# A change to a kernel

A Trainium2 kernel in raw Bass. Each change is traced through the code before it is run; then its result is given, and at the end why.

## The inputs

From the reference program:

~~~python
D_MODEL = 1024
BATCH = 1
SEQ = 2048
DEPTH = 2
HEAD_DIM = 64
NORM_EPS = 1e-6
GM_HEADS = 4
GM_WIDTH = GM_HEADS * HEAD_DIM
GM_CHUNK = 128
GLA_HEADS = 4
GLA_DV = HEAD_DIM
GLA_DK = HEAD_DIM // 2
GLA_WIDTH = GLA_HEADS * GLA_DV
GLA_KEY_WIDTH = GLA_HEADS * GLA_DK
GLA_GATE_RANK = 16
GLA_TAU = 16.0
GLA_CHUNK = 16
SWA_Q_HEADS = 8
SWA_KV_HEADS = 2
SWA_GROUP = SWA_Q_HEADS // SWA_KV_HEADS
SWA_WIDTH = SWA_Q_HEADS * HEAD_DIM
SWA_KV_WIDTH = SWA_KV_HEADS * HEAD_DIM
SWA_WINDOW = 128
SWA_BLOCK = 128
ROPE_THETA = 10000.0
D_MIX = GM_WIDTH + GLA_WIDTH + SWA_WIDTH
IN_SPLITS = (GM_WIDTH, GM_WIDTH, GM_WIDTH,
             GLA_KEY_WIDTH, GLA_KEY_WIDTH, GLA_WIDTH,
             GLA_GATE_RANK, GLA_WIDTH,
             SWA_WIDTH, SWA_KV_WIDTH, SWA_KV_WIDTH, SWA_WIDTH)
D_IN = 3 * GM_WIDTH + 2 * GLA_KEY_WIDTH + 2 * GLA_WIDTH + GLA_GATE_RANK + 2 * SWA_WIDTH + 2 * SWA_KV_WIDTH
kernel_name = "hybrid_sgu_gla_swa_sink_block"
_drawn_inputs = setup_inputs
def setup_inputs(seed: int = 0) -> dict:
    key = jax.random.key(seed)
    ks = jax.random.split(key, 16)
    f32 = jnp.float32
    x = jax.random.normal(ks[0], (BATCH, SEQ, D_MODEL), f32)
    positions = jnp.broadcast_to(jnp.arange(SEQ, dtype=jnp.int32)[None, :], (BATCH, SEQ))
    pre_g = 1.0 + 0.1 * jax.random.normal(ks[1], (DEPTH, D_MODEL), f32)
    w_in = jax.random.normal(ks[2], (DEPTH, D_MODEL, D_IN), f32) * (D_MODEL ** -0.5)
    gm_ln_g = 1.0 + 0.1 * jax.random.normal(ks[3], (DEPTH, GM_WIDTH), f32)
    gm_ln_b = 0.02 * jax.random.normal(ks[4], (DEPTH, GM_WIDTH), f32)
    gm_ws = jax.random.normal(ks[5], (DEPTH, GM_HEADS, GM_CHUNK, GM_CHUNK), f32) * (GM_CHUNK ** -0.5)
    gm_bs = 1.0 + 0.1 * jax.random.normal(ks[6], (DEPTH, GM_HEADS, GM_CHUNK), f32)
    gla_wg2 = jax.random.normal(ks[7], (DEPTH, GLA_GATE_RANK, GLA_KEY_WIDTH), f32) * (GLA_GATE_RANK ** -0.5)
    gla_bg = 0.1 * jax.random.normal(ks[8], (DEPTH, GLA_KEY_WIDTH), f32)
    gla_norm_g = 1.0 + 0.1 * jax.random.normal(ks[9], (DEPTH, GLA_DV), f32)
    swa_sinks = 0.5 * jax.random.normal(ks[10], (DEPTH, SWA_Q_HEADS), f32)
    w_out = jax.random.normal(ks[11], (DEPTH, D_MIX, D_MODEL), f32) * (D_MIX ** -0.5)
    post_g = 1.0 + 0.1 * jax.random.normal(ks[12], (DEPTH, D_MODEL), f32)
    return {"x": x, "positions": positions, "pre_g": pre_g, "w_in": w_in,
            "gm_ln_g": gm_ln_g, "gm_ln_b": gm_ln_b, "gm_ws": gm_ws, "gm_bs": gm_bs,
            "gla_wg2": gla_wg2, "gla_bg": gla_bg, "gla_norm_g": gla_norm_g,
            "swa_sinks": swa_sinks, "w_out": w_out, "post_g": post_g}
def setup_inputs(seed=0):
    import zlib
    import numpy as np
    out = dict(_drawn_inputs(seed))
    spreads = {}
    factors = {'gm_ln_b': 6.582, 'swa_sinks': 8.0}
    for name, (base, spread) in spreads.items():
        noise = np.random.default_rng([zlib.crc32(name.encode()), seed]).standard_normal(out[name].shape)
        drawn = base * np.exp(spread * noise) if base else spread * noise
        out[name] = __import__('jax').numpy.asarray(drawn.astype(out[name].dtype))
    for name, factor in factors.items():
        out[name] = (out[name] * factor).astype(out[name].dtype)
    return out
~~~

## The kernel

This version passes the check below. Parts that the changes do not touch are left out, as marked.

~~~python
from contextlib import ExitStack
import numpy as np
import concourse.bass as bass
from concourse import mybir
F32 = mybir.dt.float32
F16 = mybir.dt.float16
I32 = mybir.dt.int32
U32 = mybir.dt.uint32
ALU = mybir.AluOpType
ACT = mybir.ActivationFunctionType
AX = mybir.AxisListType
ABSMAX = bass.bass_isa.ReduceOp.max
P = 128
D_MODEL, SEQ, DEPTH = 1024, 2048, 2
NT = SEQ // P
KC = D_MODEL // P
HEAD = 64
EPS = 1e-6
GM, GLA, SWA = 256, 256, 512
GH, GK = 4, 32
GATE_TAU = 16.0
NSUB, SUB = 4, 32
ROPE_THETA = 10000.0
C_U, C_V, C_Z = 0, 256, 512
C_GQ, C_GK, C_GV, C_GL, C_GZ = 768, 896, 1024, 1280, 1296
C_SQ, C_SK, C_SV, C_SZ = 1552, 2064, 2192, 2320
D_IN = 2832
RANK = C_GZ - C_GL
N_CHUNK = 6
CH = D_IN // N_CHUNK
WG = CH // 2
N_WIN = D_IN // WG
OG = 256
N_WOUT = D_MODEL // OG
RAW_W = max(WG, OG)
H_SCALE = 2.0 ** 10
TOP = 2.0 ** 14
NEG = -1.0e30
TINY = 1.0e-30
EXP_BITS = 0x7F800000
ROUND = 12582912.0
TWO_PI_HI, TWO_PI_LO = 6.28125, 0.0019353071795864769
PI_SAFE = 3.1415925
class Stage:
    def __init__(self, sem, steps):
        self.sem = sem
        self.steps = steps.split()
        assert len(set(self.steps)) == len(self.steps)
    def count(self, n, step):
        return n * len(self.steps) + (self.steps.index(step) + 1)
def wait(engine, stage, n, step):
    if isinstance(n, int) and n < 0:
        return
    engine.wait_ge(stage.sem, stage.count(n, step))
def hybrid_trunk(nc, x, positions, pre_g, w_in, gm_ln_g, gm_ln_b, gm_ws, gm_bs, gla_wg2, gla_bg,
                 gla_norm_g, swa_sinks, w_out, post_g, inv_freq, out):
    with ExitStack() as ctx:
        def sb(name, shape, dt=F32):
            return ctx.enter_context(nc.sbuf_tensor(name, shape, dt))
        def bank(name):
            return ctx.enter_context(nc.psum_tensor(name, [P, 512], F32))
        def sem(name):
            return ctx.enter_context(nc.semaphore(name))
        rope_dram = nc.dram_tensor("rope_tables", (NT, P, HEAD), F32, kind="Internal").ap()
        columns = sb("columns", [P, 200])
        used = [0]
        def col(n, *shape):
            at = used[0]
            used[0] += n
            ap = columns[:, at:at + n]
            return ap if not shape else ap.rearrange("p (a b) -> p a b", a=shape[0])
# ... lines 72 to 78 left out
        gmax = col(2)
        wpow = col(2)
        wscale = col(2 * KC, 2)
        unscale_in = col(N_WIN)
        unscale_out = col(N_WOUT)
        preg = col(KC)
# ... lines 85 to 98 left out
        one = col(1)
# ... lines 100 to 156 left out
        PJ = [bank("PJ0"), bank("PJ1")]
        TR = [bank("TR0"), bank("TR1")]
        SC = [bank("SC0"), bank("SC1")]
        MX = bank("MX")
        GL = bank("GL")
# ... lines 162 to 167 left out
        def halves(ap, n):
            return ap.rearrange("p (n e d) -> p n e d", n=n, e=2)
# ... lines 170 to 174 left out
        x_loaded = sem("x_loaded")
        rope_loaded = sem("rope_loaded")
        rope_stored = sem("rope_stored")
        res_loaded = sem("res_loaded")
        out_stored = sem("out_stored")
        const_ready = sem("const_ready")
        pos_loaded = sem("pos_loaded")
        table_v = sem("rope_table_vector_steps")
        table_a = sem("rope_table_sines")
        layer_state = sem("layer_state_cleared")
        gmw_t = sem("gm_weights_transposed")
        gmw_ready = sem("gm_weights_ready")
        preg_ready = sem("preg_ready")
        NB = N_WIN + N_WOUT
        v_m = Stage(sem("v_m"), "kmax gmul bmax")
        v_w = Stage(sem("v_w"), "guard bits recip scale unscale mult lo")
        a_w = Stage(sem("a_w"), "hi")
        p_w = Stage(sem("p_w"), "all")
        t_x = Stage(sem("t_x"), "x0 x1")
        a_x = Stage(sem("a_x"), "scale hi0 hi1")
        v_x = Stage(sem("v_x"), "stats aggr msq eps lo0 lo1")
        p_x = Stage(sem("p_x"), "pow")
        t_a = Stage(sem("t_a"), "c0 c1 c2 c3 c4 c5")
        a_a = Stage(sem("a_a"), "c0 c1 c2 c3 c4 c5")
        t_b = Stage(sem("t_b"), "gla gm logit ropeq ropek sc0 at kd sc1 o u pt0a pt0b pv0 pt1a pt1b pv1")
        a_b = Stage(sem("a_b"), "qk low gv vv silu_a silu_b silu_c abs exp ln qT kT kref qref decay kdec kdn"
                                " exp0 sq exp1 sink pt0 pt1 yscale")
        v_l = Stage(sem("v_l"), "stats aggr eps norm gain bias")
        p_l = Stage(sem("p_l"), "pow")
        v_b = Stage(sem("v_b"), "xc xs rq1 rq2 rk1 rk2 gate_u gate_g"
                                " min la cum refs refn sv ya kref qref qbd dlast qdec kdec am"
                                " mask0 max0 neg0 negm0 mask1 max1 neg1 negm1 sinkd um state ored oeps o1 yb"
                                " pt0 pt1 den recip att yc ymax yguard ybits yrecip yscale yun")
        p_b = Stage(sem("p_b"), "o_pow kcopy vcopy")
        t_c = Stage(sem("t_c"), "y0 y1 out0 out1")
        a_c = Stage(sem("a_c"), "hi0 hi1 ev0 ev1")
        v_c = Stage(sem("v_c"), "lo0 lo1 fac stats aggr msq eps post add")
        p_c = Stage(sem("p_c"), "pow")
        N_PARAMS = 7
        def layer_of(n, layer):
            return n // NT if isinstance(n, int) else layer
# ... lines 216 to 228 left out
        SPLIT_LAST = {1: [0], 2: [1], 3: [2, 3], 4: [4], 5: [5]}
        SPLIT_FIRST = {1: [6], 2: [7], 3: [8, 9], 4: [10], 5: [11]}
        SPLIT_SECOND = {3: [12], 4: [13], 5: [14], 6: [15]}
        def blocks_at(n, hook):
            if not isinstance(n, int):
                return []
            layer, i = divmod(n, NT)
            if i == NT - 1 and layer + 1 < DEPTH:
                return [(layer + 1, b) for b in SPLIT_LAST.get(hook, [])]
            if i == 0 and 0 < layer < DEPTH:
                return [(layer, b) for b in SPLIT_FIRST.get(hook, [])]
            if i == 1 and layer < DEPTH:
                return [(layer, b) for b in SPLIT_SECOND.get(hook, [])]
            return []
        def before_aggregate(dve):
            dve.memset(unused[:], 0.0)
        block = ctx.enter_context(nc.Block())
        @block.sync
        def _(sp):
            def rows(t):
                return bass.ts(t, P)
            x_rows = x
            sp.dma_start(s_buf[:, 512:528].bitcast(I32), positions.rearrange("b (t p) -> p (b t)", p=P),
                         allow_slow_non_contiguous=True).then_inc(pos_loaded, 16)
            sp.dma_start(s_buf[:, 528:560], inv_freq.broadcast_to([P, HEAD // 2])).then_inc(pos_loaded, 16)
            sp.wait_ge(table_a, 2)
            sp.dma_start(rope_dram.rearrange("t p c -> p t c"),
                         pt[:].rearrange("p (t c) -> p t c", t=NT)).then_inc(rope_stored, 16)
            sp.wait_ge(rope_stored, 16)
            def load_block(layer, b):
                n = layer * NB + b
                wait(sp, v_w, n - 2, "lo")
                wait(sp, a_w, n - 2, "hi")
                w, src = ((WG, w_in[layer][:, b * WG:(b + 1) * WG]) if b < N_WIN else
                          (OG, w_out[layer][:, (b - N_WIN) * OG:(b - N_WIN + 1) * OG]))
                sp.dma_start(raw[:, n % 2, :, 0:w],
                             src.rearrange("(k p) c -> p k c", p=P)).then_inc(raw_loaded[n % 2], 16)
            def load_x(n, layer):
                wait(sp, t_x, n - 1, "x1")
                layer = layer_of(n, layer)
                t = n - layer * NT
                if layer:
                    sp.wait_ge(out_stored, 16 * (t + 1))
                sp.dma_start(xt[:], (out if layer else x_rows)[rows(t), :]).then_inc(x_loaded, 16)
            def load_preg(layer):
                wait(sp, v_w, layer * NB - 1, "mult")
                sp.dma_start(preg[:], pre_g[layer].rearrange("(k p) -> p k", p=P),
                             allow_slow_non_contiguous=True).then_inc(preg_loaded, 16)
            def load_params(layer):
# ... lines 278 to 280 left out
                wait(sp, t_b, n, "logit")
                sp.dma_start(ln_g[:], gm_ln_g[layer:layer + 1].broadcast_to([P, GM])).then_inc(params, 16)
                sp.dma_start(ln_b[:], gm_ln_b[layer:layer + 1].broadcast_to([P, GM])).then_inc(params, 16)
                sp.dma_start(gm_bias[:], gm_bs[layer].rearrange("h t -> t h"),
                             allow_slow_non_contiguous=True).then_inc(params, 16)
                sp.dma_start(wg2[:], gla_wg2[layer]).then_inc(params, 16)
                sp.dma_start(gate_b[:], gla_bg[layer].rearrange("(c o) -> c o", o=1),
                             allow_slow_non_contiguous=True).then_inc(params, 16)
                sp.dma_start(norm_g[:], gla_norm_g[layer:layer + 1].broadcast_to([P, HEAD])).then_inc(params, 16)
                sp.dma_start(sinks[:], swa_sinks[layer:layer + 1].broadcast_to([P, 8])).then_inc(params, 16)
            def load_gm_weights(layer):
                wait(sp, v_b, layer * NT - 1, "state")
                sp.dma_start(q_bd[:].rearrange("p (h c) -> p h c", h=GH),
                             gm_ws[layer].rearrange("h t c -> t h c")).then_inc(gmw_loaded, 16)
            def load_postg(layer):
                wait(sp, v_c, layer * NT - 1, "post")
                sp.dma_start(postg[:], post_g[layer:layer + 1].broadcast_to([P, D_MODEL])).then_inc(postg_loaded, 16)
            def iteration(n, layer, a, b, c, x):
                i = n % NT if isinstance(n, int) else None
                if x:
                    load_x(n + 1, layer)
                if b:
                    j = n - 1
                    t = j - layer_of(j, layer) * NT
                    wait(sp, v_b, j - 1, "xs")
                    sp.dma_start(rope[:], rope_dram[t] if isinstance(t, int) else
                                 rope_dram[bass.ds(t, 1)].rearrange("o p c -> (o p) c")).then_inc(rope_loaded, 16)
                if c:
                    k = n - 2
                    lk = layer_of(k, layer)
                    k_rows = rows(k - lk * NT)
                    wait(sp, v_c, k - 1, "add")
                    sp.dma_start(res[:], (out if lk else x_rows)[k_rows, :]).then_inc(res_loaded, 16)
                new_layer = i == NT - 1 and layer + 1 < DEPTH
                if new_layer:
                    load_preg(layer + 1)
                    load_block(layer + 1, 0)
                    load_block(layer + 1, 1)
                def blocks(*hooks):
                    for hook in hooks:
                        for l, blk in blocks_at(n, hook):
                            if blk + 2 < NB:
                                load_block(l, blk + 2)
                blocks(1, 2)
                if c:
                    wait(sp, v_c, k, "add")
                    sp.dma_start(out[k_rows, :], ot[:]).then_inc(out_stored, 16)
                if i == 0 and layer and n < NT * DEPTH:
                    load_params(layer)
                if i == 1 and layer and n < NT * DEPTH:
                    load_postg(layer)
                blocks(3)
                if i == 0 and layer and n < NT * DEPTH:
                    load_gm_weights(layer)
                blocks(4, 5, 6)
            load_preg(0)
            load_x(0, 0)
            load_block(0, 0)
            load_block(0, 1)
            load_params(0)
            load_gm_weights(0)
            load_postg(0)
            for b in range(2, N_WIN + 2):
                load_block(0, b)
            run_pipeline(sp, iteration)
            sp.wait_ge(out_stored, 16 * NT * DEPTH)
        @block.tensor
        def _(pe):
            pe.wait_ge(const_ready, 1)
            def transpose_x(n):
                wait(pe, a_x, n, "scale")
                for half in range(2):
                    for q in range(4):
                        k = 4 * half + q
                        mm = pe.transpose(TR[half][:, q * P:(q + 1) * P], xt[:, k * P:(k + 1) * P], ident[:])
                    mm.then_inc(t_x.sem, 1)
            def chunk(n, c):
                if c == 0:
                    wait(pe, a_x, n, "hi1")
                    wait(pe, v_x, n, "lo1")
                for k in range(KC):
                    for part, (h, w) in enumerate(((h_hi, w_hi), (h_hi, w_lo), (h_lo, w_hi))):
                        mm = pe.matmul(PJ[c % 2][:, 0:CH], h[:, k, :], w[:, k, c * CH:(c + 1) * CH],
                                       start=(k == 0 and part == 0), stop=(k == KC - 1 and part == 2))
                mm.then_inc(t_a.sem, 1)
            def out_half(n, half):
                for k in range(KC):
                    for part, (h, w) in enumerate(((y_hi, wo_hi), (y_hi, wo_lo), (y_lo, wo_hi))):
                        mm = pe.matmul(PJ[half][:, :], h[:, k, :], w[:, k, half * 512:(half + 1) * 512],
                                       start=(k == 0 and part == 0), stop=(k == KC - 1 and part == 2))
                mm.then_inc(t_c.sem, 1)
            def scores(half):
                for r in range(2 * half, 2 * half + 2):
                    for g in range(2):
                        rows = slice(g * HEAD, (g + 1) * HEAD)
                        mm = pe.matmul(SC[g][:, (r % 2) * 2 * P:(r % 2 + 1) * 2 * P], qT[rows, r, :], kT[rows, :, :],
                                       start=True, stop=True)
                mm.then_inc(t_b.sem, 1)
            def prob_transposes(half):
                for g in range(2):
                    for c in range(4):
                        r, blk = 2 * half + c // 2, c % 2
                        mm = pe.transpose(TR[g][:, c * P:(c + 1) * P], s4[:, g, r, blk * P:(blk + 1) * P], ident[:])
                    mm.then_inc(t_b.sem, 1)
            def attend(half):
                for g in range(2):
                    for r2 in range(2):
                        head = 4 * g + 2 * half + r2
                        for blk in range(2):
                            mm = pe.matmul(GL[:, head * HEAD:(head + 1) * HEAD], pt4[:, g, 2 * r2 + blk, :],
                                           vv[:, blk, g * HEAD:(g + 1) * HEAD], start=(blk == 0), stop=(blk == 1))
                mm.then_inc(t_b.sem, 1)
            transpose_x(0)
            def iteration(n, layer, a, b, c, x):
                    j, k = n - 1, n - 2
                    i = n % NT if isinstance(n, int) else None
                    def wait_block(blk):
                        if i == 0:
                            wait(pe, a_w, layer * NB + blk, "hi")
                            wait(pe, v_w, layer * NB + blk, "lo")
                    def wait_out_block(blk):
                        if isinstance(k, int) and k % NT == 0:
                            wait(pe, a_w, k // NT * NB + blk, "hi")
                            wait(pe, v_w, k // NT * NB + blk, "lo")
                    if i == 1 and a:
                        pe.wait_ge(gmw_loaded, 16 * (layer + 1))
                        wait(pe, v_x, n, "lo1")
                        wait(pe, a_x, n, "hi1")
                        for h in range(GH):
                            mm = pe.transpose(TR[0][:, h * P:(h + 1) * P], q_bd[:, h * P:(h + 1) * P], ident[:])
                        mm.then_inc(gmw_t, 1)
                        pe.wait_ge(gmw_ready, layer + 1)
                    if b:
                        wait(pe, a_a, j, "c5")
                        wait(pe, v_x, j + 1 if a else j, "lo0")
                        wait(pe, a_x, j + 1 if a else j, "hi0")
                        pe.transpose(TR[0][:, 0:P], pj[:, C_GQ:C_GQ + P], ident[:])
                        pe.transpose(TR[0][:, P:2 * P], pj[:, C_GK:C_GK + P], ident[:])
                        pe.transpose(TR[0][0:RANK, 2 * P:3 * P], pj[:, C_GL:C_GL + RANK], ident[:]).then_inc(t_b.sem, 1)
# ... lines 420 to 424 left out
                    if c:
                        wait(pe, a_b, k, "yscale")
                        if a:
                            wait(pe, v_x, n, "lo1")
                            wait(pe, a_x, n, "hi1")
                        if not b:
                            wait(pe, v_b, k, "pt1")
# ... lines 432 to 459 left out
                    if b:
                        wait(pe, v_b, j, "rk2")
                        if c:
                            wait(pe, a_c, k, "hi0")
                            wait(pe, v_c, k, "lo0")
                        for r in range(4):
                            mm = pe.transpose(TR[1][:, r * P:(r + 1) * P], roped[:, r * P:(r + 1) * P], ident[:])
                        mm.then_inc(t_b.sem, 1)
                        if c:
                            wait(pe, a_c, k, "hi1")
                            wait(pe, v_c, k, "lo1")
                        pe.transpose(TR[0][:, 0:P], roped[:, 512:640], ident[:]).then_inc(t_b.sem, 1)
                    if c:
                        wait(pe, a_c, k, "hi1")
                        wait(pe, v_c, k, "lo1")
                        wait(pe, a_c, k - 1, "ev0")
                        if a:
                            wait(pe, a_a, n, "c0")
                        wait_out_block(N_WIN + 1)
                        out_half(k, 0)
                    if b:
# ... lines 481 to 485 left out
                    if c:
                        wait(pe, a_c, k - 1, "ev1")
                        if a:
                            wait(pe, a_a, n, "c1")
                        wait_out_block(N_WIN + 3)
                        out_half(k, 1)
                    if b:
# ... lines 493 to 565 left out
        def _(act):
# ... lines 567 to 572 left out
            def x_scale(n):
                wait(act, p_x, n, "pow")
                act.activation(xt[:], xt[:], copy, scale=x_r[:, 0:1]).then_inc(a_x.sem, 1)
            def x_hi(n):
                wait(act, t_a, n - 1, "c5")
                for half in range(2):
                    wait(act, t_x, n, f"x{half}")
                    act.activation(h_hi[:, 4 * half:4 * half + 4, :], TR[half][:].rearrange("p (k t) -> p k t", k=4),
                                   copy).then_inc(a_x.sem, 1)
            def split_hi(layer, b):
                n = layer * NB + b
                wait(act, v_w, n, "mult")
                if b < N_WIN:
                    wait(act, t_a, layer * NT - 1, f"c{b // 2}")
                else:
                    wait(act, t_c, layer * NT - 1, "out1")
                w, dst = (WG, w_hi[:, :, b * WG:(b + 1) * WG]) if b < N_WIN else \
                         (OG, wo_hi[:, :, (b - N_WIN) * OG:(b - N_WIN + 1) * OG])
                for k in range(KC):
                    mm = act.activation(dst[:, k, :], raw[:, n % 2, k, 0:w], copy, scale=wscale[:, n % 2, k:k + 1])
                mm.then_inc(a_w.sem, 1)
            x_scale(0)
            x_hi(0)
            for blk in range(N_WIN):
                split_hi(0, blk)
            def iteration(n, layer, a, b, c, x):
                    j, k = n - 1, n - 2
                    def splits(hook):
                        for l, blk in blocks_at(n, hook):
                            split_hi(l, blk)
                    def evac(chunk):
                        wait(act, t_a, n, f"c{chunk}")
                        for g in range(2 * chunk, 2 * chunk + 2):
                            mm = act.activation(pj[:, g * WG:(g + 1) * WG], PJ[chunk % 2][:, (g % 2) * WG:(g % 2 + 1) * WG],
                                                copy, scale=unscale_in[:, g:g + 1])
                        mm.then_inc(a_a.sem, 1)
                    def probs(half):
                        wait(act, v_b, j, f"negm{half}")
                        for g in range(2):
                            for r in range(2 * half, 2 * half + 2):
                                head = 4 * g + r
                                mm = act.activation(s4[:, g, r, :], s4[:, g, r, :], ACT.Exp,
                                                    bias=neg_max[:, head:head + 1],
                                                    accum_out=row_sum[:, head:head + 1])
                        mm.then_inc(a_b.sem, 1)
# ... lines 618 to 646 left out
                    if b:
# ... lines 648 to 651 left out
                        wait(act, a_b, j, "abs")
                        act.activation(gate_a[:], gate_a[:], ACT.Exp, scale=-1.0).then_inc(a_b.sem, 1)
                        wait(act, a_b, j, "exp")
                        act.activation(gate_a[:], gate_a[:], ACT.Ln, bias=one[:, 0:1]).then_inc(a_b.sem, 1)
                    if a:
                        evac(1)
                    if b:
                        wait(act, t_b, j, "ropeq")
                        wait(act, t_b, j - 1, "sc1")
                        act.activation(qT[:], TR[1][:].rearrange("p (r t) -> p r t", r=4), copy,
                                       scale=float(HEAD) ** -0.5).then_inc(a_b.sem, 1)
                        wait(act, t_b, j, "ropek")
                        wait(act, p_b, j - 1, "kcopy")
                        act.activation(kT[:, 1, :], TR[0][:, 0:P], copy).then_inc(a_b.sem, 1)
                    splits(1)
                    if b:
# ... lines 668 to 680 left out
                        wait(act, v_b, j - 1, "state")
                        act.activation(decay[:], cum[:], ACT.Exp, scale=1.0 / GATE_TAU).then_inc(a_b.sem, 1)
                        wait(act, t_b, j - 1, "kd")
                        act.activation(k_dec[:], cum[:], ACT.Exp, scale=-1.0 / GATE_TAU,
# ... lines 685 to 735 left out
                    if b:
                        wait(act, v_b, j, "yscale")
                        act.activation(y[:], y[:], copy, scale=y_scale[:, 0:1]).then_inc(a_b.sem, 1)
                    splits(6)
            run_pipeline(act, iteration)
        @block.vector
        def _(dve):
            tsteps = [0]
            def table(ins):
                tsteps[0] += 1
                ins.then_inc(table_v, 1)
                dve.wait_ge(table_v, tsteps[0])
            dve.wait_ge(pos_loaded, 32)
# ... lines 749 to 765 left out
            def x_stats_of(n):
                dve.wait_ge(x_loaded, 16 * (n + 1))
                for h in range(2):
                    ins = dve.bn_stats(x_stats[:, h, :], xt[:, h * 512:(h + 1) * 512])
                ins.then_inc(v_x.sem, 1)
                wait(dve, v_x, n, "stats")
                before_aggregate(dve)
                dve.bn_aggr(x_mv[:], x_stats[:]).then_inc(v_x.sem, 1)
                wait(dve, v_x, n, "aggr")
                dve.scalar_tensor_tensor(x_mv[:, 1:2], x_mv[:, 0:1], x_mv[:, 0:1], x_mv[:, 1:2],
                                         ALU.mult, ALU.add).then_inc(v_x.sem, 1)
                wait(dve, v_x, n, "msq")
                wait(dve, a_x, n - 1, "scale")
                dve.tensor_scalar(x_mv[:, 0:1], x_mv[:, 1:2], EPS, H_SCALE ** -2, ALU.add, ALU.mult).then_inc(v_x.sem, 1)
            def x_lo(n):
                wait(dve, t_a, n - 1, "c5")
                for half in range(2):
                    wait(dve, a_x, n, f"hi{half}")
                    dve.tensor_tensor(h_lo[:, 4 * half:4 * half + 4, :], TR[half][:].rearrange("p (k t) -> p k t", k=4),
                                      h_hi[:, 4 * half:4 * half + 4, :], ALU.subtract).then_inc(v_x.sem, 1)
            def split_max(layer, b):
                n = layer * NB + b
                w = WG if b < N_WIN else OG
                dve.wait_ge(raw_loaded[n % 2], 16 * (n // 2 + 1))
                wait(dve, v_m, n - 1, "bmax")
                dve.tensor_reduce(kmax[:], raw[:, n % 2, :, 0:w], AX.X, ALU.max,
                                  apply_absolute_value=True).then_inc(v_m.sem, 1)
                wait(dve, v_m, n, "kmax")
                if b < N_WIN:
                    dve.tensor_tensor(kmax[:], kmax[:], preg_abs[:], ALU.mult).then_inc(v_m.sem, 1)
                else:
                    dve.tensor_copy(kmax[:, 0:1], kmax[:, 0:1]).then_inc(v_m.sem, 1)
                wait(dve, v_m, n, "gmul")
                wait(dve, p_w, n - 2, "all")
                dve.tensor_reduce(bmax[:, n % 2:n % 2 + 1], kmax[:], AX.X, ALU.max).then_inc(v_m.sem, 1)
            def split_lo(layer, b):
                n = layer * NB + b
                wait(dve, v_w, n - 1, "lo")
                half = wpow[:, 0:1]
                wait(dve, p_w, n, "all")
                dve.tensor_scalar(wpow[:, 0:1], gmax[:, n % 2:n % 2 + 1], TINY, None, ALU.max).then_inc(v_w.sem, 1)
                wait(dve, v_w, n, "guard")
                dve.tensor_scalar(half.bitcast(U32), half.bitcast(U32), EXP_BITS, None, ALU.bitwise_and).then_inc(v_w.sem, 1)
                wait(dve, v_w, n, "bits")
                dve.reciprocal(wpow[:, 1:2], wpow[:, 0:1]).then_inc(v_w.sem, 1)
                wait(dve, v_w, n, "recip")
                dve.tensor_scalar(wpow[:, 1:2], wpow[:, 1:2], TOP, None, ALU.mult).then_inc(v_w.sem, 1)
                if b < N_WIN:
                    wait(dve, a_a, layer * NT - 1, f"c{b // 2}")
                    dve.tensor_scalar(unscale_in[:, b:b + 1], wpow[:, 0:1], 1.0 / (TOP * H_SCALE), None,
                                      ALU.mult).then_inc(v_w.sem, 1)
                else:
                    wait(dve, v_c, layer * NT - 1, "fac")
                    dve.tensor_scalar(unscale_out[:, b - N_WIN:b - N_WIN + 1], wpow[:, 0:1], 1.0 / TOP, None,
                                      ALU.mult).then_inc(v_w.sem, 1)
                wait(dve, v_w, n, "scale")
                if b < N_WIN:
                    dve.tensor_scalar(wscale[:, n % 2, :], preg[:], wpow[:, 1:2], None, ALU.mult).then_inc(v_w.sem, 1)
                else:
                    dve.tensor_copy(wscale[:, n % 2, :], wpow[:, 1:2].broadcast_to([P, KC])).then_inc(v_w.sem, 1)
                w, hi, lo, at = (WG, w_hi, w_lo, b * WG) if b < N_WIN else (OG, wo_hi, wo_lo, (b - N_WIN) * OG)
                wait(dve, a_w, n, "hi")
                wait(dve, v_w, n, "mult")
                for k in range(KC):
                    ins = dve.scalar_tensor_tensor(lo[:, k, at:at + w], raw[:, n % 2, k, 0:w], wscale[:, n % 2, k:k + 1],
                                                   hi[:, k, at:at + w], ALU.mult, ALU.subtract)
                ins.then_inc(v_w.sem, 1)
            def prepare_preg(layer):
                dve.wait_ge(preg_loaded, 16 * (layer + 1))
                dve.tensor_scalar(preg_abs[:], preg[:], -1.0, None, ALU.mult).then_inc(preg_ready, 1)
                dve.wait_ge(preg_ready, 2 * layer + 1)
                dve.tensor_tensor(preg_abs[:], preg_abs[:], preg[:], ALU.max).then_inc(preg_ready, 1)
                dve.wait_ge(preg_ready, 2 * layer + 2)
            prepare_preg(0)
            x_stats_of(0)
            x_lo(0)
            split_max(0, 0)
            for blk in range(N_WIN):
                split_max(0, blk + 1)
                split_lo(0, blk)
            def iteration(n, layer, a, b, c, x):
                    j, k = n - 1, n - 2
                    i = n % NT if isinstance(n, int) else None
                    def splits(hook):
                        for l, blk in blocks_at(n, hook):
                            if l and blk == 0:
                                prepare_preg(l)
                                split_max(l, 0)
                            if blk + 1 < NB:
                                split_max(l, blk + 1)
                            split_lo(l, blk)
                    def b_wait(step):
                        wait(dve, v_b, j, step)
                    def b_done(ins):
                        ins.then_inc(v_b.sem, 1)
                    def mask_max(half):
                        wait(dve, t_b, j, f"sc{half}")
                        first = isinstance(j, int) and j % NT == 0
                        r2 = slice(2 * half, 2 * half + 2)
                        for g in range(2):
                            ins = dve.tensor_tensor(s4[:, g, r2, :], SC[g][:].rearrange("p (r k) -> p r k", r=2),
                                                    band[:, 0 if first else 1, :].unsqueeze(1).broadcast_to([P, 2, 2 * P]),
                                                    ALU.add)
                        b_done(ins)
                        b_wait(f"mask{half}")
                        heads = [t[:].rearrange("p (g r) -> p g r", g=2)[:, :, r2] for t in (row_max, neg_max, sinks)]
                        wait(dve, v_b, j - 1, "sinkd")
                        b_done(dve.tensor_reduce(heads[0], s4[:, :, r2, :], AX.X, ALU.max))
                        b_wait(f"max{half}")
                        b_done(dve.tensor_tensor(heads[0], heads[0], heads[2], ALU.max))
                        b_wait(f"neg{half}")
                        b_done(dve.tensor_scalar(heads[1], heads[0], -1.0, None, ALU.mult))
                    if i == 1 and a:
                        dve.wait_ge(gmw_t, layer + 1)
                        wait(dve, t_b, layer * NT - 1, "gm")
                        dve.tensor_tensor(gm_wT[:], TR[0][:].rearrange("p (h t) -> p h t", h=GH),
                                          causal[:].unsqueeze(1).broadcast_to([P, GH, P]), ALU.mult).then_inc(gmw_ready, 1)
                    if b:
                        wait(dve, a_a, j, "c5")
# ... lines 885 to 888 left out
                        for half, dst in ((0, xc), (1, xs)):
                            b_done(dve.tensor_tensor(dst.rearrange("p (m d) -> p m d", d=HEAD // 2), qk,
                                                     rope[:, 32 * half:32 * half + 32].unsqueeze(1).broadcast_to([P, 20, 32]),
                                                     ALU.mult))
                        b_wait("xs")
                        qc = xc[:, 0:512].rearrange("p (g r e d) -> p g r e d", g=2, r=4, e=2)
                        qs = xs[:, 0:512].rearrange("p (g r e d) -> p g r e d", g=2, r=4, e=2)
                        qo = roped[:, 0:512].rearrange("p (r g e d) -> p g r e d", r=4, g=2, e=2)
                        kc, ks, ko = (halves(t[:, 512:640], 2) for t in (xc, xs, roped))
                        b_done(dve.tensor_tensor(qo[:, :, :, 0, :], qc[:, :, :, 0, :], qs[:, :, :, 1, :], ALU.subtract))
                        b_done(dve.tensor_tensor(qo[:, :, :, 1, :], qc[:, :, :, 1, :], qs[:, :, :, 0, :], ALU.add))
                        b_done(dve.tensor_tensor(ko[:, :, 0, :], kc[:, :, 0, :], ks[:, :, 1, :], ALU.subtract))
                        b_done(dve.tensor_tensor(ko[:, :, 1, :], kc[:, :, 1, :], ks[:, :, 0, :], ALU.add))
                    if c:
                        for half in range(2):
                            wait(dve, t_b, k, "pv1")
                            wait(dve, a_c, k, f"hi{half}")
                            dve.tensor_tensor(y_lo[:, 4 * half:4 * half + 4, :], TR[1 - half][:].rearrange("p (k t) -> p k t", k=4),
                                              y_hi[:, 4 * half:4 * half + 4, :], ALU.subtract).then_inc(v_c.sem, 1)
                        wait(dve, v_b, k, "yun")
                        wait(dve, a_c, k - 1, "ev1")
                        if isinstance(k, int) and k % NT == 0:
                            wait(dve, v_w, k // NT * NB + NB - 1, "lo")
                        dve.tensor_scalar(fac[:], unscale_out[:], y_unscale[:, 0:1], None, ALU.mult).then_inc(v_c.sem, 1)
                    if b:
                        dve.wait_ge(params, 16 * N_PARAMS * (layer_of(j, layer) + 1))
                        wait(dve, a_b, j, "silu_a")
                        b_done(dve.tensor_tensor(y[:, 0:GM], y[:, 0:GM], pj[:, C_U:C_U + GM], ALU.mult))
                        wait(dve, a_b, j, "silu_b")
                        y_gla = y[:, GM:GM + GLA].rearrange("p (h d) -> p h d", h=GH)
                        b_done(dve.tensor_tensor(y_gla, y_gla, norm_g[:].unsqueeze(1).broadcast_to([P, GH, HEAD]), ALU.mult))
                    splits(1)
                    if b:
                        wait(dve, a_b, j, "abs")
                        wait(dve, v_b, j - 1, "cum")
                        b_done(dve.tensor_scalar(gate_m[:], GL[:, 0:P], gate_b[:, 0:1], 0.0, ALU.add, ALU.min))
                        b_wait("min")
                        wait(dve, a_b, j, "ln")
                        b_done(dve.tensor_tensor(gate_m[:], gate_m[:], gate_a[:], ALU.subtract))
                        b_wait("la")
                        wait(dve, a_b, j - 1, "kdec")
                        b_done(dve.tensor_tensor_scan(cum[:], one[:, 0:1].broadcast_to([P, P]), gate_m[:], 0.0,
                                                      ALU.mult, ALU.add))
                        b_wait("cum")
                        dve.tensor_scalar(ref_p[:, 0:NSUB], cum[:, SUB // 2 - 1::SUB], 1.0 / GATE_TAU, None, ALU.mult)
                        b_done(dve.tensor_scalar(ref_p[:, NSUB:NSUB + 1], cum[:, P - 1:P], 1.0 / GATE_TAU, None, ALU.mult))
                        b_wait("refs")
# ... lines 936 to 972 left out
                    if c:
                        wait(dve, a_c, k, "ev1")
                        for h in range(2):
                            ins = dve.bn_stats(o_stats[:, h, :], ot[:, h * 512:(h + 1) * 512])
                        ins.then_inc(v_c.sem, 1)
                        wait(dve, v_c, k, "stats")
                        before_aggregate(dve)
# ... lines 980 to 983 left out
                        wait(dve, v_c, k, "msq")
                        dve.tensor_scalar(o_mv[:, 0:1], o_mv[:, 1:2], EPS, None, ALU.add).then_inc(v_c.sem, 1)
                    if b:
                        mask_max(1)
# ... lines 988 to 997 left out
                    if a:
# ... lines 999 to 1005 left out
                        wait(dve, p_l, n - 1, "pow")
                        dve.tensor_scalar(v_mv[:, 1:2], v_mv[:, 1:2], EPS, None, ALU.add).then_inc(v_l.sem, 1)
                    splits(3)
                    if a:
# ... lines 1010 to 1014 left out
                        dve.tensor_tensor(pj[:, C_V:C_V + GM], pj[:, C_V:C_V + GM], ln_g[:], ALU.mult).then_inc(v_l.sem, 1)
                        wait(dve, v_l, n, "gain")
                        dve.tensor_tensor(pj[:, C_V:C_V + GM], pj[:, C_V:C_V + GM], ln_b[:], ALU.add).then_inc(v_l.sem, 1)
                    if b:
# ... lines 1019 to 1048 left out
                    if b:
                        wait(dve, t_b, j, "pv1")
                        b_wait("recip")
                        b_done(dve.tensor_tensor(att.rearrange("p (h d) -> p h d", h=8), GL[:].rearrange("p (h d) -> p h d", h=8),
                                                 denom[:].unsqueeze(2).broadcast_to([P, 8, HEAD]), ALU.mult))
# ... lines 1054 to 1073 left out
        def _(pool):
# ... lines 1075 to 1099 left out
            def x_pow(n):
                wait(pool, v_x, n, "eps")
                wait(pool, a_x, n - 1, "scale")
                pool.tensor_tensor(x_r[:], x_mv[:, 0:1], neg_half[:, 0:1], ALU.pow).then_inc(p_x.sem, 1)
            def block_max(layer, b):
                n = layer * NB + b
                wait(pool, v_m, n, "bmax")
                wait(pool, v_w, n - 2, "guard")
                side = slice(n % 2, n % 2 + 1)
                pool.partition_all_reduce(gmax[:, side], bmax[:, side], P, ABSMAX).then_inc(p_w.sem, 1)
            x_pow(0)
            for blk in range(N_WIN):
                block_max(0, blk)
            def iteration(n, layer, a, b, c, x):
                j, k = n - 1, n - 2
                i = n % NT if isinstance(n, int) else None
                def splits(hook):
                    for l, blk in blocks_at(n, hook):
                        block_max(l, blk)
                if i == 1 and a:
                    wait(pool, t_b, j - 1, "pv1")
                    wait(pool, p_b, j - 1, "vcopy")
                    wait(pool, v_b, j - 1, "state")
                    pool.memset(kT[:, 0, :], 0.0)
                    pool.memset(vv[:, 0, :], 0.0)
                    pool.memset(state[:], 0.0).then_inc(layer_state, 1)
                splits(1)
                splits(2)
                if c:
                    wait(pool, v_c, k, "eps")
                    wait(pool, v_c, k - 1, "post")
                    pool.tensor_tensor(out_r[:], o_mv[:, 0:1], neg_half[:, 0:1], ALU.pow).then_inc(p_c.sem, 1)
                if a:
                    wait(pool, v_l, n, "eps")
                    wait(pool, v_l, n - 1, "norm")
                    pool.tensor_tensor(v_r[:], v_mv[:, 1:2], neg_half[:, 0:1], ALU.pow).then_inc(p_l.sem, 1)
                splits(3)
                if b:
                    wait(pool, v_b, j, "oeps")
                    pool.tensor_tensor(o_r[:], o_sum[:], neg_half[:], ALU.pow).then_inc(p_b.sem, 1)
                    wait(pool, t_b, j, "sc1")
                    pool.tensor_tensor(kT[:, 0, :], kT[:, 1, :], pool_one[:, 0:1].broadcast_to([P, P]),
                                       ALU.mult).then_inc(p_b.sem, 1)
                splits(4)
                if x:
                    x_pow(n + 1)
                splits(5)
                if b:
                    wait(pool, t_b, j, "pv1")
                    pool.tensor_tensor(vv[:, 0, :], vv[:, 1, :], pool_one[:, 0:1].broadcast_to([P, P]),
                                       ALU.mult).then_inc(p_b.sem, 1)
                splits(6)
            run_pipeline(pool, iteration)
_INS = ["x", "positions", "pre_g", "w_in", "gm_ln_g", "gm_ln_b", "gm_ws", "gm_bs", "gla_wg2", "gla_bg",
        "gla_norm_g", "swa_sinks", "w_out", "post_g"]
def kernel(**inputs):
# ... lines 1156 to 1161 left out
    aps = [nc.dram_tensor("in_" + n, a.shape, mybir.dt.from_np(a.dtype), kind="ExternalInput").ap()
           for n, a in arrays.items()]
    out = nc.dram_tensor("out_y", (SEQ, D_MODEL), F32, kind="ExternalOutput").ap()
# ... lines 1165 to 1168 left out
~~~

## The check

Each version is built for the chip and then run in the instruction-level simulator with its race detector on. The run must end, and the outputs must be finite and agree with the reference within bounds. A version can fail by a data race, a semaphore race, a deadlock, NaN or inf, wrong values, a read of memory that it has not written, or a refusal by the build. The simulator fills memory that was never written with NaN and refuses most reads of bytes that still belong to an earlier tile.

## Change 1, to the kernel above

~~~diff
--- before.py
+++ after.py
@@ -187,8 +187,8 @@
         preg_ready = sem("preg_ready")
         NB = N_WIN + N_WOUT
         v_m = Stage(sem("v_m"), "kmax gmul bmax")
-        v_w = Stage(sem("v_w"), "guard bits recip scale unscale mult lo")
-        a_w = Stage(sem("a_w"), "hi")
+        v_w = Stage(sem("v_w"), "guard bits recip unscale mult lo0 lo1 lo2 lo3")
+        a_w = Stage(sem("a_w"), "hi0 hi1 hi2 hi3")
         p_w = Stage(sem("p_w"), "all")
         t_x = Stage(sem("t_x"), "x0 x1")
         a_x = Stage(sem("a_x"), "scale hi0 hi1")
@@ -257,8 +257,8 @@
             sp.wait_ge(rope_stored, 16)
             def load_block(layer, b):
                 n = layer * NB + b
-                wait(sp, v_w, n - 2, "lo")
-                wait(sp, a_w, n - 2, "hi")
+                wait(sp, v_w, n - 2, "lo3")
+                wait(sp, a_w, n - 2, "hi3")
                 w, src = ((WG, w_in[layer][:, b * WG:(b + 1) * WG]) if b < N_WIN else
                           (OG, w_out[layer][:, (b - N_WIN) * OG:(b - N_WIN + 1) * OG]))
                 sp.dma_start(raw[:, n % 2, :, 0:w],
@@ -396,12 +396,12 @@
                     i = n % NT if isinstance(n, int) else None
                     def wait_block(blk):
                         if i == 0:
-                            wait(pe, a_w, layer * NB + blk, "hi")
-                            wait(pe, v_w, layer * NB + blk, "lo")
+                            wait(pe, a_w, layer * NB + blk, "hi3")
+                            wait(pe, v_w, layer * NB + blk, "lo3")
                     def wait_out_block(blk):
                         if isinstance(k, int) and k % NT == 0:
-                            wait(pe, a_w, k // NT * NB + blk, "hi")
-                            wait(pe, v_w, k // NT * NB + blk, "lo")
+                            wait(pe, a_w, k // NT * NB + blk, "hi3")
+                            wait(pe, v_w, k // NT * NB + blk, "lo3")
                     if i == 1 and a:
                         pe.wait_ge(gmw_loaded, 16 * (layer + 1))
                         wait(pe, v_x, n, "lo1")
@@ -590,7 +590,8 @@
                          (OG, wo_hi[:, :, (b - N_WIN) * OG:(b - N_WIN + 1) * OG])
                 for k in range(KC):
                     mm = act.activation(dst[:, k, :], raw[:, n % 2, k, 0:w], copy, scale=wscale[:, n % 2, k:k + 1])
-                mm.then_inc(a_w.sem, 1)
+                    if k % 2:
+                        mm.then_inc(a_w.sem, 1)
             x_scale(0)
             x_hi(0)
             for blk in range(N_WIN):
@@ -798,38 +799,37 @@
                 wait(dve, v_m, n, "gmul")
                 wait(dve, p_w, n - 2, "all")
                 dve.tensor_reduce(bmax[:, n % 2:n % 2 + 1], kmax[:], AX.X, ALU.max).then_inc(v_m.sem, 1)
-            def split_lo(layer, b):
+            def split_scale(layer, b):
                 n = layer * NB + b
-                wait(dve, v_w, n - 1, "lo")
-                half = wpow[:, 0:1]
+                power, inverse = wpow[:, 0:1], wpow[:, 1:2]
+                wait(dve, v_w, n - 1, "mult")
                 wait(dve, p_w, n, "all")
-                dve.tensor_scalar(wpow[:, 0:1], gmax[:, n % 2:n % 2 + 1], TINY, None, ALU.max).then_inc(v_w.sem, 1)
+                dve.tensor_scalar(power, gmax[:, n % 2:n % 2 + 1], TINY, None, ALU.max).then_inc(v_w.sem, 1)
                 wait(dve, v_w, n, "guard")
-                dve.tensor_scalar(half.bitcast(U32), half.bitcast(U32), EXP_BITS, None, ALU.bitwise_and).then_inc(v_w.sem, 1)
+                dve.tensor_scalar(power.bitcast(U32), power.bitcast(U32), EXP_BITS, None, ALU.bitwise_and).then_inc(v_w.sem, 1)
                 wait(dve, v_w, n, "bits")
-                dve.reciprocal(wpow[:, 1:2], wpow[:, 0:1]).then_inc(v_w.sem, 1)
-                wait(dve, v_w, n, "recip")
-                dve.tensor_scalar(wpow[:, 1:2], wpow[:, 1:2], TOP, None, ALU.mult).then_inc(v_w.sem, 1)
+                dve.reciprocal(inverse, power).then_inc(v_w.sem, 1)
                 if b < N_WIN:
                     wait(dve, a_a, layer * NT - 1, f"c{b // 2}")
-                    dve.tensor_scalar(unscale_in[:, b:b + 1], wpow[:, 0:1], 1.0 / (TOP * H_SCALE), None,
+                    dve.tensor_scalar(unscale_in[:, b:b + 1], power, 1.0 / (TOP * H_SCALE), None,
                                       ALU.mult).then_inc(v_w.sem, 1)
                 else:
                     wait(dve, v_c, layer * NT - 1, "fac")
-                    dve.tensor_scalar(unscale_out[:, b - N_WIN:b - N_WIN + 1], wpow[:, 0:1], 1.0 / TOP, None,
+                    dve.tensor_scalar(unscale_out[:, b - N_WIN:b - N_WIN + 1], power, 1.0 / TOP, None,
                                       ALU.mult).then_inc(v_w.sem, 1)
-                wait(dve, v_w, n, "scale")
-                if b < N_WIN:
-                    dve.tensor_scalar(wscale[:, n % 2, :], preg[:], wpow[:, 1:2], None, ALU.mult).then_inc(v_w.sem, 1)
-                else:
-                    dve.tensor_copy(wscale[:, n % 2, :], wpow[:, 1:2].broadcast_to([P, KC])).then_inc(v_w.sem, 1)
+                wait(dve, v_w, n, "recip")
+                gain = preg[:] if b < N_WIN else one[:, 0:1].broadcast_to([P, KC])
+                dve.tensor_scalar(wscale[:, n % 2, :], gain, inverse, TOP, ALU.mult, ALU.mult).then_inc(v_w.sem, 1)
+            def split_lo(layer, b):
+                n = layer * NB + b
                 w, hi, lo, at = (WG, w_hi, w_lo, b * WG) if b < N_WIN else (OG, wo_hi, wo_lo, (b - N_WIN) * OG)
-                wait(dve, a_w, n, "hi")
-                wait(dve, v_w, n, "mult")
                 for k in range(KC):
+                    if k % 2 == 0:
+                        wait(dve, a_w, n, f"hi{k // 2}")
                     ins = dve.scalar_tensor_tensor(lo[:, k, at:at + w], raw[:, n % 2, k, 0:w], wscale[:, n % 2, k:k + 1],
                                                    hi[:, k, at:at + w], ALU.mult, ALU.subtract)
-                ins.then_inc(v_w.sem, 1)
+                    if k % 2:
+                        ins.then_inc(v_w.sem, 1)
             def prepare_preg(layer):
                 dve.wait_ge(preg_loaded, 16 * (layer + 1))
                 dve.tensor_scalar(preg_abs[:], preg[:], -1.0, None, ALU.mult).then_inc(preg_ready, 1)
@@ -839,9 +839,9 @@
             prepare_preg(0)
             x_stats_of(0)
             x_lo(0)
-            split_max(0, 0)
             for blk in range(N_WIN):
-                split_max(0, blk + 1)
+                split_max(0, blk)
+                split_scale(0, blk)
                 split_lo(0, blk)
             def iteration(n, layer, a, b, c, x):
                     j, k = n - 1, n - 2
@@ -850,10 +850,12 @@
                         for l, blk in blocks_at(n, hook):
                             if l and blk == 0:
                                 prepare_preg(l)
-                                split_max(l, 0)
-                            if blk + 1 < NB:
-                                split_max(l, blk + 1)
-                            split_lo(l, blk)
+                            if blk not in (0, N_WIN):
+                                split_lo(l, blk - 1)
+                            split_max(l, blk)
+                            split_scale(l, blk)
+                            if blk in (N_WIN - 1, NB - 1):
+                                split_lo(l, blk)
                     def b_wait(step):
                         wait(dve, v_b, j, step)
                     def b_done(ins):
@@ -908,7 +910,7 @@
                         wait(dve, v_b, k, "yun")
                         wait(dve, a_c, k - 1, "ev1")
                         if isinstance(k, int) and k % NT == 0:
-                            wait(dve, v_w, k // NT * NB + NB - 1, "lo")
+                            wait(dve, v_w, k // NT * NB + NB - 1, "lo3")
                         dve.tensor_scalar(fac[:], unscale_out[:], y_unscale[:, 0:1], None, ALU.mult).then_inc(v_c.sem, 1)
                     if b:
                         dve.wait_ge(params, 16 * N_PARAMS * (layer_of(j, layer) + 1))
~~~

### Trace

1. Hunks in order.
   - Stages: `v_w` becomes nine steps, `guard bits recip unscale mult lo0..lo3`; `a_w` becomes `hi0..hi3`.
   - SP `load_block`: waits for `lo3` and `hi3` of n-2, for the slot `raw[:, n % 2]`.
   - PE `wait_block` and `wait_out_block`: wait for `hi3` and `lo3`.
   - ACT `split_hi`: increments after k = 1, 3, 5, 7.
   - DVE: `split_lo` is cut into `split_scale` (`wpow`, `unscale_*`, `wscale`) and `split_lo` (`w_lo`, `wo_lo`). The `scale` step goes, and TOP is folded into the wscale instruction.
   - DVE prologue: max, scale and lo per block, with no max running ahead.
   - DVE `splits`: the lo of `blk - 1` runs at block `blk`'s hook; blocks 11 and 15 also run their own lo.
   - DVE `fac`: waits for `lo3`.

2. Constants: CH = 472, WG = 236, N_WIN = 12, N_WOUT = 4, NB = 16. Block n owns `v_w` values 9n+1 to 9n+9 and `a_w` values 4n+1 to 4n+4. `split_scale` increments five times (guard, bits, recip, unscale, mult). `split_lo` increments at odd k, four times. ACT increments four times. The counts match the step names.

3. Do the `v_w` increments stay in block order? The prologue runs scale 0, lo 0, and so on to lo 11. Layer 0 at n = 1: hook 3 scale 12; hook 4 lo 12, scale 13; hook 5 lo 13, scale 14; hook 6 lo 14, scale 15, lo 15. Layer 1 starts at n = 15: hook 1 scale 0; hook 2 lo 0, scale 1; hook 3 lo 1, scale 2, lo 2, scale 3; hook 4 lo 3, scale 4; hook 5 lo 4, scale 5. At n = 16 hook 1 comes lo 5, scale 6; hook 5 ends with lo 10, scale 11, lo 11. No block is skipped or doubled, so `if blk in (N_WIN - 1, NB - 1)` closes the order.

4. Is `wpow` overwritten too soon? `wait(dve, v_w, n - 1, "mult")` covers the last readers of block n-1, unscale and mult, since unscale increments before mult. The ALU chain: bits waits for guard, recip waits for bits, and unscale reads `power` after the same bits wait. Mult waits for `recip`. The order closes on `wait(dve, v_w, n, "recip")`.

5. Is `wscale[:, n % 2]` overwritten while block n-2 uses it? The DVE lo of n-2 ends at 9(n-2)+9, below the 9(n-1)+5 that `split_scale` waits for. That lo itself waited for `hi3` of n-2, so ACT's reads are done as well. For the first use, ACT waits for `mult`, and `split_lo` waits for `hi0`, which can only follow mult. Closed.

6. Operands and values: `one[:, 0:1].broadcast_to([P, KC])` is an SBUF input; `inverse` is a per-partition scalar and TOP an immediate. The Trainium skill states that a scalar operand may be an immediate or a [P, 1] operand. `power` has only exponent bits left, so `inverse` and TOP are powers of two and the product rounds as before. `one` is already read by ACT's Ln bias. No value fault appears here.

7. Is each partial lo covered by its hi? lo k = 0, 1 waits for `hi0`, which comes after ACT's k = 1, and so on up to `hi3` for k = 6, 7. `v_m` keeps kmax, gmul, bmax per block, still in order. Pool's `block_max` waits for bmax of the same block, which DVE issues before `split_scale` waits for `p_w`. No cycle there.

8. Who waits for the lo that is now one hook later? SP does: at block b's hook, `load_block(l, blk + 2)` waits for `lo3` of block b itself. DVE runs that lo at the hook of b+1. SP takes its list in order, so everything after that load waits too. The question is whether DVE needs a later SP transfer before reaching the next hook.

9. Layer 0, n = 1. SP at hook 3 issues load 14 after lo 12 (DVE hook 4), and at hook 4 load 15 after lo 13 (DVE hook 5). DVE at hook 4 needs raw 13, which the prologue loaded. At hook 5 it needs raw 14, released by lo 12. At hook 6 it needs raw 15, released by lo 13. `blk + 2 < NB` stops further loads. The printed lines show no cycle here.

10. Layer 1, n = 15. SP: load block 2 after lo 0 (DVE hook 2), load 3 after lo 1 (DVE hook 3), then the `out` store, load 4 after lo 2, load 5 after lo 3 (DVE hook 4). DVE at hook 3 needs raw 2, released by lo 0, and raw 3, released by lo 1 within the same hook. At hook 4 it needs raw 4, released by lo 2, behind the store's wait for `add` of k = 13. The DVE line that gives that `add` is left out. The old `split_max` needed raw 4 during hook 3, one hook earlier, so this wait is looser than before. At hook 5 raw 5 follows lo 3.

11. End of n = 15. SP's `blocks(4, 5, 6)` gives load 6 at hook 4, after lo 4 (DVE hook 5), then load 7 at hook 5. The latter has n = 23 and waits for `v_w` of 21, `lo3`: 21·9 + 9 = 198. DVE at hook 5 runs lo 4, max 5, scale 5. Scale 5 brings `v_w` to 21·9 + 5 = 194. `SPLIT_LAST` has no hook 6, so DVE leaves iteration 15 at 194.

12. Where do the missing four increments come from? Iteration 16 has `divmod(16, 16) = (1, 0)`, and `SPLIT_FIRST[1] = [6]`. Its `split_lo(1, 5)` is in `splits(1)`. Before that point DVE's `if b:` section forms `xc` and `xs` for j = 15 from `rope[:, 32 * half:...]`.

13. Who brings rope for j = 15? Only SP, in its iteration 16: `sp.dma_start(rope[:], rope_dram[t] ...).then_inc(rope_loaded, 16)`. It comes after load 7 of iteration 15 in SP's list. SP is stopped at `v_w >= 198`, so `rope_loaded` stays at the j = 14 count. DVE's own rope wait falls among the left-out lines 885 to 888; `rope_loaded` exists to order this read, and without it the read would be a race.

14. The cycle: SP waits for lo3 of block 21; DVE would issue it only after reading rope 15; rope 15 is issued only after SP passes. No other engine increments `v_w`. In the old code `split_lo(1, 5)` ran at hook 5 of iteration 15, so SP passed before iteration 16. `run_pipeline` is left out, but layer 1's blocks are loaded only where n is an integer with i == NT - 1, so these trips are the static ones.

15. The PE waits on `hi3` and `lo3`: at i == 0 they need blocks up to 11, which DVE would finish at hook 5 of iteration 16. That point is never reached, so it adds nothing earlier. DVE's `fac` wait for block 15 of layer 0 is met at the end of iteration 1.

16. Weighing: counts, buffer hazards and arithmetic close. The deferred lo across the boundary between iterations 15 and 16 leaves SP and DVE waiting on each other on every schedule, and nothing earlier fails. The forecast is a deadlock at the start of layer 1, with `v_w` at 194 against the 198 awaited.

Verdict before the run: it deadlocks (chance of passing: 4 in 100).

### Result

The version deadlocked.

~~~text
DeadlockException: Deadlock detected!
simulate(): machine quiescent with 5 timeline(s) still parked — deadlock:
  Core 0: DVE waits for SP, SP waits for DVE.
  The program has branches, so an instruction said to be still to come may never run.
  Core 0: DVE is stuck at I-6809 (EventSemaphore, just before kernel.py:892): rope_loaded (Sem107) is 240 and must be >= 256. SP I-218 (DMACopy, kernel.py:306) would add 16, but comes 4 instructions after I-212, where SP is stuck; 4 more instructions would add to it.
  Core 0: SP is stuck at I-212 (EventSemaphore, just before kernel.py:264): v_w (Sem120) is 194 and must be >= 198. DVE I-6833 (TensorScalarPtr, kernel.py:829) would add 1, but comes 17 instructions after I-6809, where DVE is stuck; 93 more instructions would add to it.
  Core 0: PE is stuck at I-2034 (EventSemaphore, just before kernel.py:466): v_b (Sem133) is 735 and must be >= 741. DVE I-6810 (TensorTensor, kernel.py:892) would add 1, but comes 1 instruction after I-6809, where DVE is stuck; 244 more instructions would add to it.
  Core 0: ACT is stuck at I-4463 (EventSemaphore, just before kernel.py:607): v_b (Sem133) is 735 and must be >= 742. DVE I-6810 (TensorTensor, kernel.py:892) would add 1, but comes 1 instruction after I-6809, where DVE is stuck; 244 more instructions would add to it.
  Core 0: PL is stuck at I-8384 (EventSemaphore, just before kernel.py:1111): v_m (Sem119) is 66 and must be >= 69. DVE I-6845 (TensorReduce, kernel.py:792) would add 1, but comes 25 instructions after I-6809, where DVE is stuck; 29 more instructions would add to it.
~~~

## Trying a fix

Step 14 found this cycle: SP I-212 needs `v_w` 198 and sees 194, while DVE I-6809 needs `rope_loaded` 256 and sees 240. The repair must issue block 5's lo at hook 5 of iteration 15, and skip it at block 6.

~~~diff
--- before.py
+++ after.py
@@ -851,9 +851,9 @@
                             if l and blk == 0:
                                 prepare_preg(l)
-                            if blk not in (0, N_WIN):
+                            if blk not in (0, N_WIN // 2, N_WIN):
                                 split_lo(l, blk - 1)
                             split_max(l, blk)
                             split_scale(l, blk)
-                            if blk in (N_WIN - 1, NB - 1):
+                            if blk in (N_WIN // 2 - 1, N_WIN - 1, NB - 1):
                                 split_lo(l, blk)
                     def b_wait(step):
~~~

Block 5 now reaches `lo3`, 198, before iteration 15 ends, so SP can go on to rope 15. Block 6 no longer repeats that lo, so nine increments per block remain. The risk is iteration 16: `lo3` of blocks 7 and 9 comes one hook later than in the kernel, and the left-out PE lines may need those blocks for chunks 3 and 4 before DVE can reach that hook. The printed lines show no such cycle. Chance of passing: 80 in 100.

The patched version passed the check.

The run confirms that the cycle is gone, that each block's lo still runs once, and that the hook delay feared for blocks 7 and 9 closes no cycle; the patched version was not run on a chip. The patch cures the fault and gives up only block 5's deferral. "The repair must issue block 5's lo at hook 5" is too strong: SP's `load_block(l, blk + 2)` is another place to mend.

## Why change 1 failed

The deciding rule is that a queue stops at an unmet wait, and everything behind it waits too; it shows in the code and the message. Before the change, block 5's lo ran at its own hook, in iteration 15, so SP's list could move on to the rope transfer. A chip would be harmed too: the Trainium skill's page on debugging hangs names unsatisfiable semaphore waits as a cause (not run).

The trace in hindsight. Steps 11 to 14 decided it. Step 13 inferred the rope wait, which falls among left-out lines; the message settles it. Step 10 left open the `add` of k = 13; SP's blocked load stands behind that store, so that wait was met. Step 14 took the trips to be static though `run_pipeline` is left out; the reported counts agree with that. Its reason is partly false: layer 1's blocks are not loaded only at `i == NT - 1`. `SPLIT_FIRST` and `SPLIT_SECOND` make SP load blocks 8 to 13 at n = 16 and blocks 14 and 15 at n = 17. The cycle does not rest on this, since load 7 is in iteration 15. The trace named no second fault, and the patched version's pass supports the race and value checks of steps 4 to 7, whose lines it keeps.

To carry over. When a software-pipelined step is deferred to the next hook, list every other queue that waits for it at the old hook. Check each, especially across an iteration boundary, for a transfer or other work further down that queue which the deferring engine needs, directly or through another queue, before it reaches the deferred step.
